# A change to a kernel

A Trainium2 kernel in raw Bass. Each change is traced through the code before it is run; then its result is given, and at the end why.

## The inputs

From the reference program:

~~~python
D_MODEL = 1024
BATCH = 1
SEQ = 512
DEPTH = 2
DEC_BATCH = 8
DEC_SEQ = 8
PAST_LEN = 256
PAGE_SIZE = 128
D_ATTN = D_MODEL // 2
ATTN_HEAD_DIM = 64
N_ATTN_HEADS = D_ATTN // ATTN_HEAD_DIM
ATTN_SCALE = ATTN_HEAD_DIM ** -0.5
D_REC = D_MODEL - D_ATTN
REC_EXPAND = 128
N_REC_HEADS = D_REC // REC_EXPAND
REC_DV = D_REC // N_REC_HEADS
REC_CHUNK = 64
D_FF = 4 * D_MODEL
DILATED_PATTERNS = ((128, 1), (512, 4), (2048, 16))
MAX_WINDOW = max(w for w, _ in DILATED_PATTERNS)
BAND_BLOCK = 128
NUM_BUCKETS = 32
MAX_DISTANCE = MAX_WINDOW
RMS_EPS = 1e-6
NEG_INF = -1e30
MIN_FORGET = 1e-30
IN_COLS = 4 * D_REC + 3 * D_ATTN
kernel_name = "hymba_hgrn2_dilated_swa_decoder_step"
_drawn_inputs = setup_inputs
def setup_inputs(seed: int = 0) -> dict:
    key = jax.random.key(seed)
    ks = jax.random.split(key, 18)
    f32 = jnp.float32
    nrm = lambda k, shape, scale: scale * jax.random.normal(k, shape, f32)
    win = min(MAX_WINDOW, PAST_LEN)
    return {
        "x_prompt": nrm(ks[0], (BATCH, SEQ, D_MODEL), 1.0),
        "x_sample": nrm(ks[1], (DEC_BATCH, DEC_SEQ, D_MODEL), 1.0),
        "state_hgrn": nrm(ks[2], (DEPTH, DEC_BATCH, N_REC_HEADS, REC_EXPAND, REC_DV), 0.5),
        "cache_k": nrm(ks[3], (DEPTH, DEC_BATCH, win, N_ATTN_HEADS, ATTN_HEAD_DIM), 1.0),
        "cache_v": nrm(ks[4], (DEPTH, DEC_BATCH, win, N_ATTN_HEADS, ATTN_HEAD_DIM), 1.0),
        "rel_bias": nrm(ks[5], (NUM_BUCKETS, N_ATTN_HEADS), 0.5),
        "lb_raw": nrm(ks[6], (DEPTH, D_REC), 0.5),
        "w_in": nrm(ks[7], (DEPTH, D_MODEL, IN_COLS), D_MODEL ** -0.5),
        "w_out": nrm(ks[8], (DEPTH, D_MODEL, D_MODEL), D_MODEL ** -0.5),
        "w_up": nrm(ks[9], (DEPTH, D_MODEL, D_FF), D_MODEL ** -0.5),
        "w_down": nrm(ks[10], (DEPTH, D_FF, D_MODEL), D_FF ** -0.5),
        "g_mix_pre": 1.0 + nrm(ks[11], (DEPTH, D_MODEL), 0.02),
        "g_mix_post": 1.0 + nrm(ks[12], (DEPTH, D_MODEL), 0.02),
        "g_mlp_pre": 1.0 + nrm(ks[13], (DEPTH, D_MODEL), 0.02),
        "g_mlp_post": 1.0 + nrm(ks[14], (DEPTH, D_MODEL), 0.02),
        "g_rec_out": 1.0 + nrm(ks[15], (DEPTH, D_REC), 0.02),
        "g_attn_out": 1.0 + nrm(ks[16], (DEPTH, D_ATTN), 0.02),
    }
def setup_inputs(seed=0):
    import zlib
    import numpy as np
    out = dict(_drawn_inputs(seed))
    spreads = {}
    factors = {'g_mix_post': 3.021,
     'g_mlp_pre': 3.179,
     'g_mlp_post': 9.603,
     'g_rec_out': 18.788,
     'g_attn_out': 10.838}
    for name, (base, spread) in spreads.items():
        noise = np.random.default_rng([zlib.crc32(name.encode()), seed]).standard_normal(out[name].shape)
        drawn = base * np.exp(spread * noise) if base else spread * noise
        out[name] = __import__('jax').numpy.asarray(drawn.astype(out[name].dtype))
    for name, factor in factors.items():
        out[name] = (out[name] * factor).astype(out[name].dtype)
    return out
~~~

## The kernel

This version passes the check below. Parts that the changes do not touch are left out, as marked.

~~~python
from collections import namedtuple
from contextlib import ExitStack
import numpy as np
import concourse.bass as bass
from concourse import mybir
F32 = mybir.dt.float32
F32R = mybir.dt.float32r
U8 = mybir.dt.uint8
ALU = mybir.AluOpType
ACT = mybir.ActivationFunctionType
AX = mybir.AxisListType
P = 128
DEPTH, D, FF = 2, 1024, 4096
TP, NB, TB = 512, 8, 8
TS = NB * TB
TT = TP + TS
KC = D // P
HR, HA, DH = 4, 8, 64
HP = HA // 2
PAST = 256
# ... lines 21 to 26 stand in the diff
N_PAR = 4 * KC + HR + HP
NQ = 4
LEVELS, S_LEVELS = 8, 4
BLOCKS = 100
RING = 4
WIDE = (320, 256)
FIRST = (0, 320)
PRO = (64, 0)
TILES = (((64, P), (192, P), (0, TS)), ((0, P), (P, P)))
Out = namedtuple("Out", "n l ph i kind h k tile loads last ev evn")
# ... lines 37 to 41 left out
def phases():
    i_units = []
    for h in range(2):
        units = []
        for kind in ORDER[h]:
            o = KINDS.index(kind)
            if kind in ("I", "V"):
                for pair in range(2):
                    units.append(((4 * o + 2 * pair, 4 * o + 2 * pair + 1),
                                  [(kind, h, pair, t) for t in range(len(TILES[h]))]))
# ... lines 52 to 60 left out
    seq = [("IA", i_units[0]), ("IB", i_units[1][:cut]), ("OA", o_units(0)), ("IB", i_units[1][cut:])]
# ... lines 62 to 70 left out
def schedule():
    outs, loads, lo_on, count = [], [], [], {"a": 0, "d": 0}
    for l in range(DEPTH):
        at = {}
        for ph, units in phases():
            for blocks, made in units:
                mine = tuple(range(len(loads), len(loads) + len(blocks)))
                loads += [l * BLOCKS + b for b in blocks]
                for j, (kind, h, k, tile) in enumerate(made):
# ... lines 80 to 85 left out
def steps_at():
    at = {}
    def put(ph, i, *step):
        at.setdefault((ph, i), []).append(step)
    put("IA", 1, "norm_sum", 3, 1)
    for p in range(6):
        put("IA", 1 + p, "post", 3, 1, p)
    put("IA", 8, "norm_sum", 0, 1)
    for p in range(5):
        put("IA", 9 + p, "pre", 0, 1, p)
    for lv in range(LEVELS):
        for g in range(2):
            put("IA", 9 + 2 * lv + g, "lev", 0, lv, g)
    put("IA", 18, "bias_in", 0, 0)
    put("IA", 18, "bias_in", 0, 1)
    put("IA", 25, "state_in", 0)
# ... lines 102 to 108 stand in the diff
    put("IA", 28, "v_store", 0)
    span = [("IA", i) for i in range(32)] + [("IB", i) for i in range(IB_CUT)]
    for u in range(8):
        put(*span[26 + u], "pv", 0, u)
        put(*span[25 + u], "pt", 0, u)
        put(*span[24 + u], "sc", 0, u)
    put("IA", 26, "bias_in", 0, 2)
    put("IA", 28, "bias_in", 0, 3)
    put("IB", 0, "upd", 0)
    put("IB", 0, "state_in", 1)
    put("IB", 0, "vc_in", 0)
    put("IB", 1, "v_t")
# ... lines 121 to 131 stand in the diff
        put("IB", 4 + 2 * p, "s_pv", p)
        put("IB", 3 + 2 * p, "s_pt", p)
        put("IB", 2 + 2 * p, "s_div", p)
        put("IB", 1 + 2 * p, "s_sc", p)
        if p + 1 < HP:
            put("IB", 1 + 2 * p, "kc_in", p + 1)
            put("IB", 1 + 2 * p, "kc_own", p + 1)
# ... lines 139 to 144 stand in the diff
    put("IB", 16, "a_spr", 0, 1)
    for lv in range(LEVELS):
        for g in range(2):
            i = 10 + max(0, 2 * lv + g - 1)
            put(*(("IB", i) if i < IB_CUT else ("OA", i - IB_CUT)), "lev", 1, lv, g)
    put("OA", 7, "k_t", 1)
    put("IB", 18, "upd", 1)
    put("IB", 18, "norm_sum", 1, 0)
# ... lines 153 to 162 left out
    put("IB", 25, "r_sum", 1)
    put("IB", 27, "r_spr", 1, 0)
    put("U0A", 0, "r_spr", 1, 1)
    put("U0A", 0, "state_out")
    span = [("U0A", i) for i in range(8)] + [("D0A", i) for i in range(8)]
    for u in range(8):
        put(*span[3 + u], "pv", 1, u)
        put(*span[2 + u], "pt", 1, u)
        put(*span[1 + u], "sc", 1, u)
    put("U0A", 3, "bias_in", 1, 2)
    put("U0A", 5, "bias_in", 1, 3)
    put("D0A", 3, "a_sq", 1)
    put("D0A", 4, "a_sum", 1)
    put("D0A", 6, "a_spr", 1, 0)
    put("D0A", 7, "a_spr", 1, 1)
# ... lines 178 to 190 left out
def steps_of(at, o):
# ... lines 192 to 207 left out
    if o.l == 0 and o.ph == "IA":
# ... lines 209 to 225 left out
def rel_buckets(dist):
    exact = NBUCKET // 2
    d = np.maximum(dist, exact).astype(np.float32)
    large = exact + (np.log(d / exact) / np.float32(np.log(MAXDIST / exact)) * (NBUCKET - exact)).astype(np.int32)
    return np.where(dist < exact, dist, np.minimum(large, NBUCKET - 1))
def constants():
    eye = np.eye(P, dtype=np.float32)
    row = np.arange(P)
    sums = (row[:, None] // DH == np.arange(32)[None] % 2)
    spread = (row[:, None] % 32 == np.arange(P)[None] // DH)
    seq_of_tok = (row % TS // TB)[:, None] == np.arange(NB)[None]
    pair, seq, head, tok = row // 32, row // 16 % 2, row // TB % 2, row % TB
    head_of_row = head[:, None] == np.arange(2)[None]
# ... lines 239 to 245 stand in the diff
        h = 1 << (lv - 1)
        t = r // h * 2 * h + h + r % h
        masks.append((s // (2 * h) == t // (2 * h)) & (s // h % 2 == 0))
    masks = np.stack(masks, 1).astype(np.uint8)
    dist = 511 - np.arange(NREL)
    count = sum(((dist >= 0) & (dist % d == 0) & (dist <= w)).astype(int) for w, d in WINDOWS)
    rel = np.zeros((NBUCKET + 1, NREL), np.float32)
    rel[rel_buckets(np.maximum(dist, 0)), np.arange(NREL)] = 8.0 * (count > 0)
    rel[NBUCKET] = np.where(count > 0, 8.0 * np.log(np.maximum(count, 1)), NEG)
    return cst, masks, rel
# ... lines 256 to 263 left out
def build(nc, xT, w, par, lbr, relb, s0, kcT, vc, cst_d, msk_d, rel_d, yT, sp_o, kT_o, v_o, ss_o, rel_row, rel_scr):
    ctx = ExitStack()
    at = [1152]
    def place(name, shape, dt=F32, offset=None):
        size = int(np.prod(shape[1:])) * (1 if dt == U8 else 4)
        if offset is None:
            offset = at[0]
            at[0] += (size + 31) // 32 * 32
        return nc.alloc_sbuf_tensor_at(name, list(shape), dt, offset=offset)
# ... lines 273 to 277 left out
    hh, hl, reg, key, vt, va = [], [], [], [], [], []
    for h in range(2):
        n = WIDE[h]
        for tiles, starts, name, shape, dt in ((hh, o_hh, "h_high", [P, KC, n], F32R), (hl, o_hl, "h_rest", [P, KC, n], F32R),
                                               (reg, o_reg, "reg", [P, 24, n], F32), (key, o_key, "key", [P, HP, n], F32),
                                               (vt, o_vt, "v_tok", [P, 3 - h, 512], F32),
# ... lines 284 to 286 left out
            if tiles is vt and h:
                at[0] += 4 * HP * TB
    o_f = at[0]
    at[0] += 4096
    f2 = [place(f"f_tot2_{h}", [P, HR, WIDE[h] // 2], offset=o_f) for h in range(2)]
    f4 = [place(f"f_tot4_{h}", [P, HR, WIDE[h] // 4], offset=o_f + 8 * WIDE[h]) for h in range(2)]
    f_small = [[place(f"f_tot{8 << i}_{h}", [P, HR, (WIDE[h] if i == 0 else 256) // (8 << i)]) for i in range(5)]
               for h in range(2)]
    states = place("states", [P, HR, 3, P])
    kts = place("ks_tok", [P, HR // 2 * P])
# ... lines 297 to 307 stand in the diff
    ts_new = place("ts_new", [P, HP * (TS + 2 * TB)])
    prm = place("prm", [P, DEPTH, N_PAR])
    lb = place("lb", [P, DEPTH, HR])
    lbc = place("lbc", [P, 2, HR])
    lbi = place("lb_inv", [P, DEPTH, HR])
    eps = place("eps", [P, 1])
    mx = place("mx", [P, 16])
    den = place("den", [P, 2 * HA])
    den2 = place("den2", [P, 2 * HA])
    rn = place("head_norm", [P, WIDE[0]])
    assert at[0] <= 229344, at[0]
    ident = cst[:, 0:P]
    head_spread = cst[:, P:2 * P]
    seq_mask = cst[:, 256:264]
# ... lines 322 to 327 stand in the diff
    qq = [reg[h][:, 4:8, :] for h in range(2)]
    qa = [reg[h][:, 8:12, :] for h in range(2)]
    gg = [reg[h][:, 12:16, :] for h in range(2)]
    kb = [reg[h][:, 16:20, :] for h in range(2)]
    sc = [place(f"sc{h}", [P, HR, 256], offset=part(h, 20)) for h in range(2)]
    scs = place("scs", [P, HR // 2, TS], offset=part(0, 20) + 4096)
    acc = [reg[h][:, 0:8, :] for h in range(2)]
    uh = [place(f"u_high{h}", [P, KC, WIDE[h]], F32R, offset=part(h, 8)) for h in range(2)]
    ul = [place(f"u_rest{h}", [P, KC, WIDE[h]], F32R, offset=part(h, 16)) for h in range(2)]
    o_raw, o_sq, ao = fz, qq, qa
    kt = [place("k_tok0", [P, HR, 2, P], offset=part(1, 20)), place("k_tok1", [P, HR, 2, P], offset=part(0, 16))]
    a_sq = [place(f"att_sq{h}", [P, HP, WIDE[h]], offset=o_vt[h]) for h in range(2)]
    s_in = [place(f"s_in{a}", [P, NB, P], offset=o)
            for a, o in enumerate((o_f, o_hh[0], part(1, 12), part(1, 20)))]
    v_exp = place("v_exp", [P, NB, P], offset=o_hl[0])
    kc = [place(f"kc{s}", [P, HP, PAST + TB], offset=o) for s, o in enumerate((part(0, 16), o_vt[1]))]
    vcs = [[place(f"vc{i}{s}", [P, 2, 512], offset=o) for s, o in enumerate(two)]
           for i, two in enumerate(((o_hh[0] + 16 * WIDE[0], o_hl[0] + 16 * WIDE[0]), (o_va[1], part(1, 8))))]
    mo = [place(f"mo{i}", [P, 2, P], offset=o_key[1] + 2048 * i) for i in range(2)]
    prob = [place("prob0", [P, 2, 256], offset=o_key[1]), place("prob1", [P, 2, 512], offset=o_hh[1] + 4096)]
    pt = [place("prob_t0", [P, 2, 256], offset=o_key[1] + 2048), place("prob_t1", [P, 2, 512], offset=o_hl[1] + 4096)]
    bias = [[place(f"bias0_{s}", [P, 2, 256], offset=o_va[1] + 2048 * s) for s in range(2)],
            [place(f"bias1_{s}", [P, 2, 512], offset=o) for s, o in enumerate((o_vt[0], o_f))]]
    rel_sb = place("rel_sb", [P, NREL], offset=o_key[1])
    rel_r = place("rel_r", [P, NREL], offset=o_vt[1])
    rel_l = place("rel_l", [P, HA], offset=o_vt[1] + 4 * NREL)
    ps = ctx.enter_context(nc.psum_tensor("ps", [P, 8, 512], F32))
# ... lines 355 to 361 stand in the diff
             "ss_done", "ss_max", "sp_exp", "sp_norm", "sp_t", "spt_there", "spv_done", "mo_set", "sel_done", "so_there",
             "a_sq", "a_den", "a_ms", "a_root", "a_inv", "a_spr", "a_scaled", "a_hi", "a_lo",
             "sq", "ssq", "n_ms", "n_root", "n_inv", "nap", "x_even", "x_odd", "h_hi", "h_even", "h_odd",
             "u_sq", "u_set", "dv", "st_out", "k_out", "v_out", "y_out"]
    S = {n: ctx.enter_context(nc.semaphore(n)) for n in names}
    outs, loads = schedule()
    at_slot = steps_at()
# ... lines 369 to 371 left out
    for o in outs:
        free_at[o.n] = o.last
        for v in o.last:
# ... lines 375 to 387 left out
    def pro(h, c=None):
        return slice(PRO[h], PRO[h] + 256) if c is None else slice(PRO[h] + c * P, PRO[h] + c * P + P)
    def tot(h, lv):
        return (fz[h], f2[h][:], f4[h][:])[lv] if lv < 3 else f_small[h][lv - 3][:]
    def level_of(h, lv, g):
# ... lines 393 to 395 left out
        cols = slice(0, WIDE[h]) if all_ else pro(h)
        src = tot(h, lv - 1)
        skip = TS // 8 if lv == 4 and h == 0 else 0
        f = src[:, 2 * g:2 * g + 2, skip:skip + 2 * n].rearrange("p a (n two) -> p a n two", two=2)
        return s, n, cols, f
    heads = [slice(2 * g, 2 * g + 2) for g in range(2)]
    with nc.Block() as block:
        @block.sync
        def _(sp):
# ... lines 405 to 410 left out
            for v in range(RING):
                load(v)
                if v == 0:
                    sp.dma_start(cst[:], cst_d).then_inc(S["c_in"], 16)
# ... lines 415 to 430 left out
            def rel_tab(l, n):
                b, h = n // HA, n % HA
                rows = slice(32 * (h // 2) + 16 * b + TB * (h % 2), 32 * (h // 2) + 16 * b + TB * (h % 2) + TB)
                if n == 0:
                    sp.wait_ge(S["tab_in"], 16)
                sp.dma_start(ts_cache[rows, :], bass.AP(rel_scr, h * NREL + 255, [[HA * NREL - 1, TB], [1, PAST]]))\
# ... lines 437 to 440 left out
            def state_in(l, a):
                sp.wait_ge(S["blk"], by[l, "IA", 25 if a in (0, 2) else 31].n + 1)
# ... lines 443 to 449 left out
                sp.dma_start(s_in[a][:].rearrange("p b v -> p (b v)"),
                             s0[l * HR + a:l * HR + a + 1].rearrange("o p b v -> p (o b v)")).then_inc(S[f"s0_in{a}"], 16)
            def s_upd(l, q):
                if q % 2 == 0:
                    return
                sp.wait_ge(S["s_new"], 8 * l + 2 * q + 2)
                for a in (q // 2, q // 2 + 2):
                    sp.dma_start(ss_o[l * HR + a:l * HR + a + 1].rearrange("o p b v -> p (o b v)"),
                                 s_in[a][:].rearrange("p b v -> p (b v)")).then_inc(S[f"s_out{q // 2}"], 16)
# ... lines 459 to 477 left out
            def kc_in(l, p):
                if p:
                    sp.wait_ge(S["ss_done"], HP * l + p)
                else:
                    sp.wait_ge(S["k_t"], 4 * l + 2)
# ... lines 483 to 485 left out
            def vc_in(l, p):
                if p > 1:
                    sp.wait_ge(S["spv_done"], HP * l + p - 1)
                else:
                    sp.wait_ge(S["blk"], by[l, "IA", 31].n + 1)
# ... lines 491 to 500 left out
            def v_store(l, h):
# ... lines 502 to 505 left out
                if h == 0:
                    sp.dma_start(v_o[l:l + 1, TP:TT, :].rearrange("o p n -> p (o n)"), va[0][0:TS, 2, :]).then_inc(S["v_out"], 16)
# ... lines 508 to 530 left out
        def _(pool):
# ... lines 532 to 542 left out
            def lev(l, h, lv, g):
# ... lines 544 to 547 left out
                if lv == 1:
                    if h and g == 0:
                        pool.wait_ge(S["s_out0"], 32 * l + 32)
# ... lines 551 to 557 left out
            def wide(l, i):
                if i == 0:
                    pool.wait_ge(S["v_there"], l + 1)
                    pool.wait_ge(*evicted(l, "I", 0, 1, 2))
                else:
                    pool.wait_ge(S["su_done"], 4 * l + 2)
                V.tensor_tensor(v_exp[:], vt[0][:, 2, i * P:i * P + P].unsqueeze(1).broadcast_to([P, NB, P]),
                                seq_mask.unsqueeze(2).broadcast_to([P, NB, P]), ALU.mult).then_inc(S["v_wide"], 1)
            def s_upd(l, q):
                if q == 1:
                    wide(l, 1)
            def kc_own(l, p):
                if p:
                    pool.wait_ge(S["ss_done"], HP * l + p)
                else:
                    pool.wait_ge(S["k_t"], 4 * l + 2)
                    pool.wait_ge(*evicted(l, "K", 0, HP - 1))
                for s in range(2):
                    c = TB * (2 * p + s)
                    V.tensor_copy(kc[s][:, :, PAST:PAST + TB], key[0][:, :, c:c + TB]).then_inc(S["k_own"], 1)
            def r_spr(l, h, g):
# ... lines 579 to 582 left out
            def a_spr(l, h, g):
# ... lines 584 to 594 left out
        def _(act):
            A = nc.scalar
            def high(v):
                act.wait_ge(S[f"w_in{v % RING}"], 16 * (v // RING + 1))
                A.activation(whi[:, v % RING], raw[:, v % RING], ACT.Copy).then_inc(S["w_hi"], 1)
            def square(m, c, src, n):
# ... lines 601 to 604 left out
                A.activation(sqs[:, c % 2, 0:n], src, ACT.Square).then_inc(S["sq"], 1)
# ... lines 606 to 612 left out
            def norm_sum(l, k, h):
# ... lines 614 to 617 left out
                A.activation(every[:, 0:WIDE[h]], ps[:, 7, 0:WIDE[h]], ACT.Sqrt, bias=eps[:], scale=1.0 / D)\
# ... lines 619 to 628 left out
            def pre(l, k, h, p):
# ... lines 630 to 632 left out
                for c in (2 * p, 2 * p + 1):
                    act.wait_ge(S["nap"], 8 * m + c + 1)
                    A.activation(hh[h][:, c, :], acc[h][:, c, :], ACT.Copy).then_inc(S["h_hi"], 1)
# ... lines 636 to 638 left out
            def evict(o):
# ... lines 640 to 642 left out
                if o.kind == "F":
                    A.activation(kb[o.h][:, o.k, :], src, ACT.Sigmoid, scale=-1.0)
                    A.activation(fz[o.h][:, o.k, :], src, ACT.Sigmoid).then_inc(S["ev_a"], 1)
                elif o.kind in ("Q", "G", "U"):
# ... lines 647 to 649 left out
                    if o.kind == "U":
                        A.activation(tmp[:, s, 0:n], src, ACT.Relu).then_inc(S["ev_a"], 1)
                        ups[0] += 1
                        uses[s] = (S["u_sq"], ups[0])
                    else:
                        A.activation(tmp[:, s, 0:n], src, ACT.Sigmoid).then_inc(S["gate"], 1)
                        gates[0] += 1
                        uses[s] = (S["ev_d"], o.evn)
                elif o.kind in ("I", "V"):
# ... lines 659 to 661 left out
                    dst = (vt if o.kind == "I" else va)[o.h]
                    A.activation(dst[0:rows, o.tile, 256 * o.k:256 * o.k + 256], ps[0:rows, o.n % GEMM_BANKS, 0:256],
                                 ACT.Copy).then_inc(S["ev_a"], 1)
                elif o.kind == "QA":
                    A.activation(qa[o.h][:, o.k, :], src, ACT.Copy).then_inc(S["ev_a"], 1)
                elif o.kind == "K":
                    if o.l and o.k == 0:
                        act.wait_ge(S["k_out"], 32 * o.l)
                    A.activation(key[o.h][:, o.k, :], src, ACT.Copy).then_inc(S["ev_a"], 1)
                elif o.kind == "O":
                    square(norm_no(o.l, 1, o.h), o.k, src, n)
                    A.activation(acc[o.h][:, o.k, :], src, ACT.Copy).then_inc(S["ev_a"], 1)
            def after(o):
                n = WIDE[o.h]
                if o.kind == "U":
# ... lines 677 to 681 left out
                    A.activation(tmp[:, 2 + k % 2, 0:n], tmp[:, s, 0:n], ACT.Square)
                    A.activation(uh[o.h][:, o.k, :], tmp[:, s, 0:n], ACT.Square).then_inc(S["u_sq"], 1)
                elif o.kind == "D" and o.tile == NQ - 1:
                    act.wait_ge(S["ev_d"], o.evn)
                    square(norm_no(o.l, 3, o.h), o.k, acc[o.h][:, o.k, :], n)
            def k_t(l, h):
                for g in range(2):
                    act.wait_ge(S["k_t"], 4 * l + 2 * h + g + 1)
                    A.activation(kt[h][:, heads[g]], ps[:, 3 + g, :].rearrange("p (a c n) -> p a c n", a=2, c=2), ACT.Copy)\
                        .then_inc(S["k_there"], 1)
                    if g == 1 and h == 0:
# ... lines 693 to 708 stand in the diff
            def r_sum(l, h):
                n = WIDE[h]
                act.wait_ge(S["r_ms"], 2 * l + h + 1)
                if l or h:
                    act.wait_ge(S["a_spr"], 8 * l + 4 * h)
                A.activation(rn[:, 0:n], ps[:, 2, 0:n], ACT.Sqrt, bias=eps[:], scale=1.0 / P).then_inc(S["r_root"], 1)
            def r_spr(l, h, g):
                k = 4 * l + 2 * h + g
                act.wait_ge(S["r_scaled"], k + 1)
                if g == 0:
                    if h == 0:
                        act.wait_ge(S["s_out1"], 32 * l + 32)
                    else:
                        act.wait_ge(S["blk"], by[l, "IB", 27].n + 1)
                A.activation(hh[h][:, heads[g], :], o_sq[h][:, heads[g], :], ACT.Copy).then_inc(S["r_hi"], 1)
            def sc_(l, h, u):
# ... lines 725 to 728 left out
                for s in range(2):
                    ins = A.activation(prob[h][:, s, 0:k], prob[h][:, s, 0:k], ACT.Exp, bias=mx[:, 4 + o + s:5 + o + s],
                                       scale=0.125, accum_out=den[:, c + s:c + s + 1])
                ins.then_inc(S["p_exp"], 1)
            def pt_(l, h, u):
# ... lines 734 to 739 left out
                A.activation(pt[h][:, :, 0:k], src, ACT.Copy).then_inc(S["pt_there"], 1)
            def pv(l, h, u):
# ... lines 742 to 744 left out
                A.activation(ao[h][:, u // 2, pro(h, u % 2)], src, ACT.Copy).then_inc(S["ao_there"], 1)
            def s_sc(l, p):
                act.wait_ge(S["ss_max"], 4 * (HP * l + p) + 4)
                A.activation(ps_s[:], ps_s[:], ACT.Exp, bias=mx[:, 1:2], scale=0.125,
                             accum_out=mx[:, 2:3]).then_inc(S["sp_exp"], 1)
            def s_pt(l, p):
                act.wait_ge(S["sp_t"], HP * l + p + 1)
                A.activation(pts[:, 0:2 * P], ps[:, 6, 0:256], ACT.Copy)
                A.activation(pts[0:TS, 2 * P:3 * P], ps[0:TS, 6, 256:384], ACT.Copy).then_inc(S["spt_there"], 1)
            def s_sel(l, p):
                act.wait_ge(S["sel_done"], HP * l + p + 1)
                A.activation(ao[0][:, :, 16 * p:16 * p + 16], ps[:, 7, 0:64].rearrange("p (j t) -> p j t", j=HP), ACT.Copy)\
                    .then_inc(S["so_there"], 1)
            def a_sq_(l, h):
# ... lines 759 to 761 left out
                A.activation(a_sq[h][:], ao[h], ACT.Square).then_inc(S["a_sq"], 1)
            def a_sum(l, h):
                act.wait_ge(S["a_ms"], 2 * l + h + 1)
                act.wait_ge(S["r_spr"], 8 * l + 4 * h + 4)
                if h == 0:
                    A.activation(rn[:, 0:TS], ps[:, 2, 0:TS], ACT.Sqrt, bias=eps[:], scale=1.0 / DH)
                A.activation(rn[:, pro(h)], ps[:, 2, pro(h)], ACT.Sqrt, scale=1.0 / DH).then_inc(S["a_root"], 1)
            def a_spr(l, h, g):
                k = 4 * l + 2 * h + g
                act.wait_ge(S["a_scaled"], 2 * k + 2)
                A.activation(hh[h][:, HR + 2 * g:HR + 2 * g + 2, :], a_sq[h][:, heads[g], :], ACT.Copy).then_inc(S["a_hi"], 1)
# ... lines 773 to 775 left out
            high(0)
            norm_sum(0, 0, 0)
            high(1)
            for p in range(4):
                pre(0, 0, 0, p)
            high(2)
            high(3)
# ... lines 783 to 790 stand in the diff
                if o.kind == "U":
                    after(o)
                for v in free_at[o.n]:
                    if v + RING < n_loads:
                        act.wait_ge(S["blk"], o.n + 1)
                        high(v + RING)
                if o.kind == "D":
# ... lines 798 to 800 left out
        def _(pe):
            held = {}
            def take(*keys):
                for k in keys:
                    if k in held:
                        pe.wait_ge(*held[k])
            def gemm(o):
# ... lines 808 to 811 left out
                take(bank)
                hi, lo = (uh[h], ul[h]) if o.kind == "D" else (hh[h], hl[h])
                slot = o.loads[0] % RING
                for c in range(KC):
                    if (o.ph, o.i) in ready:
                        ready[o.ph, o.i](o, c)
                    for i, (wt, xt) in enumerate(((wlo, hi), (whi, lo), (whi, hi))):
                        flags = dict(start=(c == 0 and i == 0), stop=(c == KC - 1 and i == 2))
                        if o.kind in ("I", "V"):
                            t0, rows = TILES[h][o.tile]
                            last = pe.matmul(ps[0:rows, bank, 0:256].rearrange("p (s n) -> p s n", s=2),
                                             xt[:, c, t0:t0 + rows], wt[:, slot:slot + 2, c, :], **flags)
                        else:
                            last = pe.matmul(ps[:, bank, 0:n], wt[:, slot, c, :], xt[:, c, :], **flags)
                last.then_inc(S["blk"], 1)
                held[bank] = (S["ev_" + o.ev], o.evn)
# ... lines 828 to 831 left out
            def mixed(o, c):
                pe.wait_ge(S["r_lo" if c < HR else "a_lo"], 4 * o.l + 2 * o.h + c % 4 // 2 + 1)
# ... lines 834 to 839 left out
            ready = {("IA", 0): normed, ("IB", 0): normed, ("OA", 0): mixed, ("OB", 0): mixed, ("U0A", 0): normed,
                     ("U0B", 0): normed, ("D0A", 0): upped, ("D0B", 0): upped, ("D1A", 0): upped, ("D1B", 0): upped,
                     ("D2", 0): upped, ("D2", 1): upped, ("D3A", 0): upped, ("D3B", 0): upped}
            def norm_sum(l, k, h):
                m = norm_no(l, k, h)
                pe.wait_ge(S["ssq"], 7 * m + 7)
                take(7)
                pe.matmul(ps[:, 7, 0:WIDE[h]], ones[:], ssq[:, 0:WIDE[h]], start=True, stop=True).then_inc(S["n_ms"], 1)
                held[7] = (S["n_root"], m + 1)
            def rel(l):
                pe.wait_ge(S["c_in"], 64)
                pe.wait_ge(S["one_set"], 3)
                for n, cols in enumerate((slice(0, 512), slice(512, NREL))):
                    pe.matmul(ps[0:HA, 5 + n, 0:cols.stop - cols.start], rel_l[0:NBUCKET + 1, :],
                              rel_r[0:NBUCKET + 1, cols], start=True, stop=True).then_inc(S["rel_mm"], 1)
                    held[5 + n] = (S["rel_cp"], n + 1)
            def lev(l, h, lv, g):
# ... lines 857 to 866 left out
                take(bank)
# ... lines 868 to 873 left out
                for i in range(2):
                    a = 2 * g + i
                    for c in range(2):
                        o0 = (2 * i + c) * n
                        last = pe.matmul(to(ps[:, bank, o0:o0 + n]), kb[h][:, a, pro(h, c)], right(qq[h][:, a, pro(h, c)]),
                                         start=True, stop=True)
                if h == 0 and lv < S_LEVELS:
                    n = n // 2
                    take(5 + g)
                    held[5 + g] = (S["q_up"], 16 * k + 2 * lv + g + 1)
                    for i in range(2):
                        a, o0 = 2 * g + i, i * n
                        last = pe.matmul(to(ps[TS * g:TS * g + TS, 5 + g, o0:o0 + n]), kb[0][:, a, 0:TS], right(qq[0][:, a, 0:TS]),
                                         start=True, stop=True)
                last.then_inc(S["lv"], 1)
                held[bank] = (S["q_up"], 16 * k + 2 * lv + g + 1)
            def k_t(l, h):
                k = 2 * l + h
                for g in range(2):
                    pe.wait_ge(S["k_up"], 14 * k + 12 + g + 1)
                    take(3 + g)
                    for i in range(2):
                        for c in range(2):
                            o0 = (2 * i + c) * P
                            last = pe.transpose(ps[:, 3 + g, o0:o0 + P], kb[h][:, 2 * g + i, pro(h, c)], ident)
                    n = 5 * l + 3 * h + g + 1
                    held[3 + g] = (S["k_there"], n)
                    if g == 1 and h == 0:
                        take(2)
                        for a in range(HR):
                            r, o0 = TS * (a // 2), a % 2 * P
                            last = pe.matmul(ps[r:r + TS, 2, o0:o0 + P], kb[0][:, a, 0:TS], ident, start=True, stop=True)
                        held[2] = (S["k_there"], 5 * l + 3)
                    last.then_inc(S["k_t"], 1)
            def upd(l, h):
                for g in range(2):
                    pe.wait_ge(S["k_there"], 5 * l + 3 * h + g + 1)
                    take(3 + g)
                    for i in range(2):
                        a = 2 * g + i
                        for c in range(2):
                            o0 = (2 * i + c) * P
                            last = pe.matmul(ps[:, 3 + g, o0:o0 + P], kt[h][:, a, c, :], vt[h][:, c, a * P:a * P + P],
                                             start=True, stop=True)
                    last.then_inc(S["u_done"], 1)
                    held[3 + g] = (S["st_done"], 8 * l + 4 * h + 2 * g + 2)
            def out(l, h):
                k = 2 * l + h
                for g in range(2):
                    pe.wait_ge(S["q_up"], 16 * k + 14 + g + 1)
                    pe.wait_ge(S["st_done"], 8 * l + 4 * h + 2 * g + 2)
                    take(3 + g)
                    for i in range(2):
                        a = 2 * g + i
                        for c in range(2):
                            o0 = (2 * i + c) * P
                            prev = 2 * h + c - 1
                            last = pe.matmul(ps[:, 3 + g, o0:o0 + P], vt[h][:, c, a * P:a * P + P],
                                             sc[h][:, a, c * P:c * P + P], start=True, stop=(prev < 0))
                            if prev >= 0:
                                last = pe.matmul(ps[:, 3 + g, o0:o0 + P], states[:, a, prev % 3, :],
                                                 qq[h][:, a, pro(h, c)], start=False, stop=True)
                    last.then_inc(S["o_done"], 1)
# ... lines 937 to 965 stand in the diff
                for m in range(2):
                    r = slice(TS * m, TS * m + TS)
                    last = pe.matmul(ps[:, 3 + m, :].rearrange("p (b v) -> p b v", b=4), kts[r, i * P:i * P + P],
# ... lines 969 to 976 stand in the diff
                for a in range(HR):
                    last = pe.matmul(ps[32 * a:32 * a + 32, 2, 0:WIDE[h]], ones[:, 0:32], o_sq[h][:, a, :], start=True, stop=True)
                last.then_inc(S["r_ms"], 1)
                held[2] = (S["r_root"], 2 * l + h + 1)
            def r_spr(l, h, g):
                pe.wait_ge(S["r_inv"], 2 * l + h + 1)
                take(3, 4)
                for i in range(2):
                    a = 2 * g + i
                    pe.matmul(ps[:, 3 + i, 0:WIDE[h]], ones[32 * a:32 * a + 1, :], rn[32 * a:32 * a + 1, 0:WIDE[h]],
                              start=True, stop=True).then_inc(S["r_spr"], 1)
                    held[3 + i] = (S["r_mul"], 8 * l + 4 * h + a + 1)
            def sc_(l, h, u):
# ... lines 990 to 993 left out
                take(5, 6)
                spans = [(0, min(i + 1, 2), key[0], 64)] + ([(2, i - 1, key[1], 0)] if i >= 2 else [])
                for b0, nb, src, c0 in spans:
                    for s in range(2):
                        r = slice(DH * s, DH * s + DH)
                        last = pe.matmul(ps[:, 5 + s, b0 * P:(b0 + nb) * P], qa[h][r, j, pro(h, u % 2)],
                                         src[r, j, c0:c0 + nb * P], start=True, stop=True)
                last.then_inc(S["s_done"], 1)
                held[5], held[6] = (S["s_max"], 3 * n + 1), (S["s_max"], 3 * n + 2)
            def pt_(l, h, u):
                n, i = unit(l, h, u), 2 * h + u % 2
                pe.wait_ge(S["p_exp"], n + 1)
                take(7) if h == 0 else take(3, 4)
                for s in range(2):
                    for j in range(i + 1):
                        dst = ps[:, 7, (s * (i + 1) + j) * P:(s * (i + 1) + j + 1) * P] if h == 0 else \
                            ps[:, 3 + s, j * P:j * P + P]
                        last = pe.transpose(dst, prob[h][:, s, j * P:j * P + P], ident)
                last.then_inc(S["p_t"], 1)
                for b in ((7,) if h == 0 else (3, 4)):
                    held[b] = (S["pt_there"], n + 1)
            def pv(l, h, u):
# ... lines 1016 to 1019 left out
                take(2 if h == 0 else 7)
                bank, c0 = (2 if h == 0 else 7), 0
                for j in range(i + 1):
                    for s in range(2):
                        a = 2 * jj + s
                        last = pe.matmul(ps[DH * s:DH * s + DH, bank, c0:c0 + P], va[j // 2][:, j % 2, a * DH:a * DH + DH],
                                         pt[h][:, s, j * P:j * P + P], start=(j == 0), stop=(j == i))
                last.then_inc(S["pv_done"], 1)
                held[bank] = (S["ao_there"], n + 1)
            def s_sc(l, p):
                n = HP * l + p
                pe.wait_ge(S["qb"], n + 1)
                take(5)
# ... lines 1033 to 1035 left out
                pe.wait_ge(S["k_own"], 2 * n + 2)
                for s in range(2):
                    for j in range(HP):
                        last = pe.matmul(ps[32 * j:32 * j + 32, 5, 0:PAST + TB], q[:, s, j, :], kc[s][:, j, :],
                                         start=(s == 0), stop=(s == 1))
                last.then_inc(S["ss_done"], 1)
                held[5] = (S["ss_max"], 4 * n + 2)
            def s_pt(l, p):
                n = HP * l + p
                pe.wait_ge(S["sp_norm"], n + 1)
                take(6)
                for k2 in range(2):
                    pe.transpose(ps[:, 6, k2 * P:k2 * P + P], ps_s[:, k2 * P:k2 * P + P], ident)
                pe.transpose(ps[0:TS, 6, 256:384], ps_s[:, PAST:PAST + TS], ident).then_inc(S["sp_t"], 1)
                held[6] = (S["spt_there"], n + 1)
            def s_pv(l, p):
# ... lines 1052 to 1055 left out
                take(7)
                for s in range(2):
# ... lines 1058 to 1062 left out
                    for j in range(HP):
                        q0 = 2 * P + 32 * j
                        last = pe.matmul(ps[32 * j:32 * j + 32, 7, P * s:P * s + P], pts[0:TS, q0:q0 + 32],
                                         va[0][0:TS, 2, P * j:P * j + P], start=False, stop=True)
                last.then_inc(S["spv_done"], 1)
                held[7] = (S["mo_set"], n + 1)
            def s_sel(l, p):
                n = HP * l + p
                pe.wait_ge(S["mo_set"], n + 1)
                take(7)
                for s in range(2):
                    dst = ps[:, 7, 0:TS].rearrange("p (j s t) -> p j s t", j=HP, s=2)[:, :, s, :]
                    last = pe.matmul(dst, mo[p % 2][:, s, :], tok_sel[s].rearrange("p (j t) -> p j t", j=HP), start=True, stop=True)
                last.then_inc(S["sel_done"], 1)
                held[7] = (S["so_there"], n + 1)
            def a_sum(l, h):
                pe.wait_ge(S["a_sq"], 2 * l + h + 1)
                pe.wait_ge(S["a_den"], 2 * l + h + 1)
                take(2)
                for j in range(HP):
                    pe.matmul(ps[32 * j:32 * j + 32, 2, 0:WIDE[h]], head_sum, a_sq[h][:, j, :], start=True, stop=False,
                              skip_group_check=True)
                for c in range(2):
                    for j in range(HP):
                        c0 = HA * c + 2 * j
                        last = pe.matmul(ps[32 * j:32 * j + 2, 2, pro(h, c)], den2[:, c0:c0 + 2], ident,
                                         start=False, stop=(c == 1), skip_group_check=True)
                last.then_inc(S["a_ms"], 1)
                held[2] = (S["a_root"], 2 * l + h + 1)
            def a_spr(l, h, g):
                pe.wait_ge(S["a_inv"], 2 * l + h + 1)
                take(5, 6)
                for i in range(2):
                    j = 2 * g + i
                    r = slice(32 * j, 32 * j + 2)
                    pe.matmul(ps[:, 5 + i, 0:WIDE[h]], head_spread[r, :], rn[r, 0:WIDE[h]], start=True, stop=True)\
                        .then_inc(S["a_spr"], 1)
                    held[5 + i] = (S["a_scaled"], 8 * l + 4 * h + 2 * g + i + 1)
# ... lines 1101 to 1108 stand in the diff
        @block.vector
        def _(dve):
            V = nc.vector
            own = Steps(dve, S["dv"])
            def rest(v):
                dve.wait_ge(S["w_hi"], v + 1)
                V.tensor_tensor(wlo[:, v % RING], raw[:, v % RING], whi[:, v % RING].bitcast(F32),
                                ALU.subtract).then_inc(S["w_lo_d"], 1)
# ... lines 1117 to 1134 left out
            def post(l, k, h, p):
# ... lines 1136 to 1138 left out
                cols = slice(FIRST[h], FIRST[h] + n)
# ... lines 1140 to 1153 left out
            def pre(l, k, h, p):
                m, n = norm_no(l, k, h), WIDE[h]
                gain = prm[:, l, KC * k:KC * k + KC]
                cols = slice(FIRST[h], FIRST[h] + n)
# ... lines 1158 to 1172 left out
            def evict(o):
                n = WIDE[o.h]
                src = ps[:, o.n % GEMM_BANKS, 0:n]
                if o.kind in ("Q", "G"):
                    n_gate[0] += 1
                    if o.kind == "G" and o.h and o.k == 0:
                        dve.wait_ge(S["s_out0"], 32 * o.l + 32)
                    dve.wait_ge(S["gate"], n_gate[0])
                    dst = (qq if o.kind == "Q" else gg)[o.h][:, o.k, :]
# ... lines 1182 to 1240 left out
            def lev(l, h, lv, g):
# ... lines 1242 to 1247 left out
                if lv == 0:
                    if h and g == 0:
                        dve.wait_ge(S["s_out1"], 32 * l + 32)
# ... lines 1251 to 1275 left out
            def upd(l, h):
                for a in range(HR):
                    g, o0 = a // 2, a % 2 * 256
# ... lines 1279 to 1298 left out
            def s_upd(l, q):
                i, half = q // 2, q % 2
                dve.wait_ge(S["su_done"], 4 * l + q + 1)
                for m, a in enumerate((i, i + 2)):
                    s = s_in[a][:, 4 * half:4 * half + 4, :]
                    V.tensor_tensor(s, s, f_small[0][0][:, a, 4 * half:4 * half + 4].unsqueeze(2).broadcast_to([P, 4, P]), ALU.mult)\
                        .then_inc(S["s_dec"], 1)
                for m, a in enumerate((i, i + 2)):
                    n = 8 * l + 2 * q + m + 1
                    s = s_in[a][:, 4 * half:4 * half + 4, :]
                    dve.wait_ge(S["s_dec"], n)
                    V.tensor_tensor(s, s, ps[:, 3 + m, :].rearrange("p (b v) -> p b v", b=4), ALU.add).then_inc(S["s_new"], 1)
            def r_sum(l, h):
# ... lines 1312 to 1314 left out
            def r_spr(l, h, g):
                gain = prm[:, l, 4 * KC:4 * KC + HR]
                k = 4 * l + 2 * h + g
                for i in range(2):
                    a = 2 * g + i
                    dve.wait_ge(S["r_spr"], 2 * k + i + 1)
# ... lines 1321 to 1323 left out
                if g == 0:
                    dve.wait_ge(*evicted(l, "G", h, HR - 1))
# ... lines 1326 to 1340 left out
            def sc_(l, h, u):
# ... lines 1342 to 1355 left out
            def s_sc(l, p):
# ... lines 1357 to 1375 left out
            def s_pv(l, p):
# ... lines 1377 to 1385 left out
            def a_sq_(l, h):
# ... lines 1387 to 1390 left out
            def a_sum(l, h):
# ... lines 1392 to 1394 left out
            def a_spr(l, h, g):
                gain = prm[:, l, 4 * KC + HR:4 * KC + HR + HP]
                for i in range(2):
                    j = 2 * g + i
                    n = 8 * l + 4 * h + j
                    dve.wait_ge(S["a_spr"], n + 1)
# ... lines 1401 to 1410 left out
            V.tensor_tensor(lb[:], lb[:], lbc[:, 0:1, :].broadcast_to([P, DEPTH, HR]), ALU.subtract).then_inc(S["lb_set"], 1)
# ... lines 1412 to 1423 left out
def kernel(x_prompt, x_sample, state_hgrn, cache_k, cache_v, rel_bias, lb_raw, w_in, w_out, w_up, w_down,
# ... lines 1425 to 1442 left out
    cst, masks, rel = constants()
# ... lines 1444 to 1472 left out
~~~

## The check

Each version is built for the chip and then run in the instruction-level simulator with its race detector on. The run must end, and the outputs must be finite and agree with the reference within bounds. A version can fail by a data race, a semaphore race, a deadlock, NaN or inf, wrong values, a read of memory that it has not written, or a refusal by the build. The simulator fills memory that was never written with NaN and refuses most reads of bytes that still belong to an earlier tile.

## Change 1, to the kernel above

~~~diff
--- before.py
+++ after.py
@@ -21,6 +21,7 @@
 NEG = -1.0e30
 EPS = 1.0e-6
 MIN_FORGET = 1.0e-30
+S_HEADS = (0, 2, 1, 3)
 WINDOWS = ((128, 1), (512, 4), (2048, 16))
 NBUCKET, MAXDIST = 32, 2048
 NREL = 640
@@ -102,7 +103,7 @@
     put("IA", 25, "state_in", 2)
     put("IA", 20, "q_big", 0)
     put("IA", 20, "k_store", 0)
-    put("IA", 26, "k_t", 0)
+    put("IA", 25, "k_t", 0)
     put("IA", 26, "q_big", 1)
     put("IA", 27, "kc_in", 0)
     put("IA", 27, "kc_own", 0)
@@ -121,11 +122,10 @@
     put("IB", 2, "wide", 0)
     put("IB", 1, "state_in", 3)
     put("IB", 2, "out", 0)
-    for q in range(4):
-        put("IB", 3 + q, "s_upd", q)
-    put("IB", 7, "r_sum", 0)
-    put("IB", 8, "r_spr", 0, 0)
-    put("IB", 9, "r_spr", 0, 1)
+    for e in range(HR):
+        put("IB", 2 + e, "s_rd", e)
+        put("IB", 3 + e, "s_upd", e)
+        put("IB", 3 + e, "s_o", e)
     put("IB", 0, "vc_in", 1)
     for p in range(HP):
         put("IB", 5 + 2 * p, "s_sel", p)
@@ -139,6 +139,9 @@
         if p + 2 < HP:
             put("IB", 4 + 2 * p, "vc_in", p + 2)
             put("IB", 2 + 2 * p, "q_big", p + 2)
+    put("IB", 7, "r_sum", 0)
+    put("IB", 8, "r_spr", 0, 0)
+    put("IB", 9, "r_spr", 0, 1)
     put("IB", 12, "a_sq", 0)
     put("IB", 13, "a_sum", 0)
     put("IB", 15, "a_spr", 0, 0)
@@ -239,7 +242,8 @@
     col = np.arange(HP * TB)[None]
     tok_of_row = (pair[:, None] == col // TB) & (tok[:, None] == col % TB)
     tok_of_row = np.concatenate([tok_of_row & (seq == i)[:, None] for i in range(2)], 1)
-    cst = np.concatenate([eye, spread, seq_of_tok, sums, tok_of_row, head_of_row], 1).astype(np.float32)
+    own_token = (row[:, None] % 32 == np.arange(32)[None]) & (pair[:, None] == np.arange(32)[None] // TB)
+    cst = np.concatenate([eye, spread, seq_of_tok, sums, tok_of_row, head_of_row, own_token], 1).astype(np.float32)
     s, r = np.arange(P)[:, None], np.arange(P // 2)[None]
     masks = []
     for lv in range(1, LEVELS):
@@ -297,11 +301,12 @@
     qbig = place("qbig", [P, 2, 2, HP, 32])
     ps_s = place("probs_s", [P, PAST + TS])
     pts = place("probs_st", [P, 3 * P])
+    s_tok = place("s_tok", [P, 2 * P])
     sqs = place("squares", [P, 2, WIDE[0]])
     ssq = place("square_sum", [P, WIDE[0]])
     every = place("norm_every", [P, WIDE[0]])
     tmp = place("tmp", [P, 4, WIDE[0]])
-    cst = place("cst", [P, 362])
+    cst = place("cst", [P, 394])
     ones = place("ones", [P, P])
     masks = place("masks", [P, LEVELS - 1, P // 2], U8)
     ts_cache = place("ts_cache", [P, PAST])
@@ -322,6 +327,7 @@
     head_sum = cst[:, 264:296]
     tok_sel = [cst[:, 296 + 32 * i:328 + 32 * i] for i in range(2)]
     head_mask = cst[:, 360:362]
+    own_token = cst[:, 362:394]
     def part(h, first):
         return o_reg[h] + 4 * WIDE[h] * first
     fz = [reg[h][:, 0:4, :] for h in range(2)]
@@ -355,7 +361,7 @@
     names = ["x_part0", "x_part1", "x_part2", "x_part3", "x_in1", "c_in", "l_in", "p_in", "one_set", "lb_set", "lb_exp", "rel_mm", "rel_cp", "row_in", "tab_in",
              "ts_in", "w_in0", "w_in1", "w_in2", "w_in3", "w_hi", "w_lo_p", "w_lo_d", "blk", "ev_a", "ev_d",
              "f_set", "gate", "lv", "q_up", "k_up", "k_t", "k_there", "u_done", "st_done", "o_done", "o_there",
-             "v_wide", "su_done", "s_dec", "s_new", "s0_in0", "s0_in1", "s0_in2", "s0_in3", "s_out0", "s_out1", "v_t", "v_there", "k_own", "own_done",
+             "v_wide", "su_done", "s_dec", "s_new", "s0_in0", "s0_in1", "s0_in2", "s0_in3", "s_out0", "s_out1", "v_t", "v_there", "k_own", "own_done", "s_rd", "tok_there", "s_o",
              "r_ms", "r_root", "r_inv", "r_spr", "r_mul", "r_scaled", "r_hi", "r_lo",
              "qb", "s_done", "s_max", "p_exp", "p_t", "pt_there", "pv_done", "ao_there",
              "b_in00", "b_in01", "b_in10", "b_in11", "kc_in0", "kc_in1", "vc_in00", "vc_in01", "vc_in10", "vc_in11",
@@ -693,16 +699,19 @@
                         A.activation(kts[:], ps[:, 2, 0:2 * P], ACT.Copy).then_inc(S["k_there"], 1)
             def v_t(l):
                 act.wait_ge(S["v_t"], l + 1)
-                A.activation(vt[0][TS:P, 2, 0:2 * P], ps[TS:P, 2, 0:2 * P], ACT.Copy).then_inc(S["v_there"], 1)
+                A.activation(vt[0][TS:P, 2, 0:2 * P], ps[TS:P, 6, 0:2 * P], ACT.Copy).then_inc(S["v_there"], 1)
             def out(l, h):
                 for g in range(2):
                     act.wait_ge(S["o_done"], 4 * l + 2 * h + g + 1)
                     src = ps[:, 3 + g, :].rearrange("p (a t) -> p a t", a=2)
                     A.activation(o_raw[h][:, heads[g], pro(h)], src, ACT.Copy)
                     A.activation(o_sq[h][:, heads[g], pro(h)], src, ACT.Square).then_inc(S["o_there"], 1)
-            def s_upd(l, q):
-                if q == 3:
-                    act.wait_ge(S["su_done"], 4 * l + 4)
+            def s_rd(l, e):
+                act.wait_ge(S["s_rd"], HR * l + e + 1)
+                A.activation(s_tok[:], ps[:, 2, 256:512], ACT.Copy).then_inc(S["tok_there"], 1)
+            def s_o(l, e):
+                if e == HR - 1:
+                    act.wait_ge(S["s_o"], HR * l + HR)
                     src = ps[:, 2, 0:256].rearrange("p (a t) -> p a t", a=HR)
                     A.activation(o_raw[0][:, :, 0:TS], src, ACT.Copy)
                     A.activation(o_sq[0][:, :, 0:TS], src, ACT.Square).then_inc(S["o_there"], 1)
@@ -783,8 +792,8 @@
             act.wait_ge(S["lb_set"], 2)
             A.activation(lb[:], lb[:], ACT.Exp).then_inc(S["lb_exp"], 1)
             table = {"x_sq": x_sq, "norm_sum": norm_sum, "post": post, "pre": pre, "k_t": k_t, "v_t": v_t, "out": out,
-                     "s_upd": s_upd, "r_sum": r_sum, "r_spr": r_spr, "sc": sc_, "pt": pt_, "pv": pv, "s_sc": s_sc, "s_pt": s_pt,
-                     "s_sel": s_sel, "a_sq": a_sq_, "a_sum": a_sum, "a_spr": a_spr}
+                     "s_rd": s_rd, "s_o": s_o, "r_sum": r_sum, "r_spr": r_spr, "sc": sc_, "pt": pt_, "pv": pv, "s_sc": s_sc,
+                     "s_pt": s_pt, "s_sel": s_sel, "a_sq": a_sq_, "a_sum": a_sum, "a_spr": a_spr}
             for o in outs:
                 if o.kind != "D":
                     evict(o)
@@ -937,29 +946,38 @@
                     held[3 + g] = (S["o_there"], 5 * l + 3 * h + g + 1)
             def v_t(l):
                 pe.wait_ge(*evicted(l, "I", 0, 1, 2))
+                take(6)
+                pe.matmul(ps[TS:P, 6, 0:2 * P], ident[0:TS, 0:TS], vt[0][0:TS, 2, 2 * P:4 * P], start=True, stop=True)\
+                    .then_inc(S["v_t"], 1)
+                held[6] = (S["v_there"], l + 1)
+            def s_rd(l, e):
+                a = S_HEADS[e]
+                pe.wait_ge(S[f"s0_in{a}"], 16 * (l + 1))
                 take(2)
-                pe.matmul(ps[TS:P, 2, 0:2 * P], ident[0:TS, 0:TS], vt[0][0:TS, 2, 2 * P:4 * P], start=True, stop=True)\
-                    .then_inc(S["v_t"], 1)
-                held[2] = (S["v_there"], l + 1)
+                for g in range(2):
+                    for i in range(4):
+                        last = pe.matmul(ps[32 * i:32 * i + 32, 2, 256 + P * g:256 + P * g + P], qq[0][:, a, 32 * g:32 * g + 32],
+                                         s_in[a][:, 4 * g + i, :], start=True, stop=True)
+                last.then_inc(S["s_rd"], 1)
+                held[2] = (S["tok_there"], HR * l + e + 1)
+            def s_o(l, e):
+                a = S_HEADS[e]
+                r = slice(TS * (a // 2), TS * (a // 2) + TS)
+                take(2)
+                if e:
+                    pe.wait_ge(S["own_done"], HR * l + e)
+                pe.matmul(ps[:, 2, a * TS:a * TS + TS], vt[0][r, 2, a % 2 * P:a % 2 * P + P], scs[r, a % 2, :],
+                          start=True, stop=False, skip_group_check=True).then_inc(S["own_done"], 1)
+                for g in range(2):
+                    o0 = a * TS + 32 * g
+                    last = pe.matmul(ps[:, 2, o0:o0 + 32], s_tok[:, P * g:P * g + P], own_token, start=False, stop=True,
+                                     skip_group_check=True)
+                last.then_inc(S["s_o"], 1)
+                held[2] = (S["o_there"], 5 * l + 3)
+                if e < HR - 1:
+                    held.pop(2)
             def s_upd(l, q):
                 i, half = q // 2, q % 2
-                pair = (i, i + 2)
-                if half == 0:
-                    for a in pair:
-                        pe.wait_ge(S[f"s0_in{a}"], 16 * (l + 1))
-                    take(2)
-                    held.pop(2, None)
-                for m, a in enumerate(pair):
-                    if half == 0:
-                        r = slice(TS * m, TS * m + TS)
-                        if m or i:
-                            pe.wait_ge(S["own_done"], 4 * l + 2 * i + m)
-                        pe.matmul(ps[:, 2, a * TS:a * TS + TS], vt[0][r, 2, i * P:i * P + P], scs[r, i, :],
-                                  start=(m == 0), stop=False, skip_group_check=True).then_inc(S["own_done"], 1)
-                    for b in range(4 * half, 4 * half + 4):
-                        c = b * TB
-                        pe.matmul(ps[:, 2, a * TS + c:a * TS + c + TB], s_in[a][:, b, :], qq[0][:, a, c:c + TB],
-                                  start=False, stop=(b == NB - 1), skip_group_check=True)
                 pe.wait_ge(S["v_wide"], 2 * l + i + 1)
                 pe.wait_ge(S["k_there"], 5 * l + 3)
                 take(3, 4)
@@ -969,8 +987,6 @@
                                      v_exp[r, 4 * half:4 * half + 4, :], start=True, stop=True)
                     held[3 + m] = (S["s_new"], 8 * l + 2 * q + m + 1)
                 last.then_inc(S["su_done"], 1)
-                if q == 3:
-                    held[2] = (S["o_there"], 5 * l + 3)
             def r_sum(l, h):
                 pe.wait_ge(S["o_there"], 5 * l + (3 if h == 0 else 5))
                 take(2)
@@ -1101,8 +1117,8 @@
             pe.wait_ge(S["one_set"], 2)
             norm_sum(0, 0, 0)
             table = {"norm_sum": norm_sum, "rel": rel, "lev": lev, "k_t": k_t, "v_t": v_t, "upd": upd, "out": out,
-                     "s_upd": s_upd, "r_sum": r_sum, "r_spr": r_spr, "sc": sc_, "pt": pt_, "pv": pv, "s_sc": s_sc, "s_pt": s_pt,
-                     "s_pv": s_pv, "s_sel": s_sel, "a_sum": a_sum, "a_spr": a_spr}
+                     "s_rd": s_rd, "s_o": s_o, "s_upd": s_upd, "r_sum": r_sum, "r_spr": r_spr, "sc": sc_, "pt": pt_, "pv": pv,
+                     "s_sc": s_sc, "s_pt": s_pt, "s_pv": s_pv, "s_sel": s_sel, "a_sum": a_sum, "a_spr": a_spr}
             for o in outs:
                 gemm(o)
                 steps(o, table)
~~~

### Trace

1. The diff in order.
- `S_HEADS = (0, 2, 1, 3)` fixes the head order for two new steps.
- `k_t` for half 0 moves from IA 26 to IA 25 (banks 3, 4, 2; `kt[0]`, `kts`).
- The loop over `e` puts `s_rd` at IB 2+e, then `s_upd` and `s_o` at IB 3+e. `r_sum` and `r_spr` move later in the list but keep slots IB 7, 8, 9.
- `own_token`, 32 columns, joins `cst`, which grows from 362 to 394. `s_tok` [P, 256] is new.
- Semaphores `s_rd`, `tok_there`, `s_o` are new.
- ACT: `v_t` reads bank 6; `s_rd` copies bank 2 columns 256:512 to `s_tok`; `s_o` at e=3 does the copy once done at q=3.
- PE: `v_t` writes bank 6; `s_rd` and `s_o` replace the bank 2 half of `s_upd`; `held[2]` moves with them.
- Both tables gain the new names.

2. Constants. The columns are 128+128+8+32+64+2 = 362, and `own_token` takes 362:394, which matches the new `place`. For row 32i+r the mask is 1 when r = c and i = c // 8. Rows of `s_tok` block g hold, at row 32i+r, token 32g+r against sequence 4g+i. Column c therefore picks row 32(c//8)+c: token 32g+c with sequence 4g+c//8. Example g=1, c=17: i=2, sequence 6, token 49, and 49//8 = 6. The arithmetic is right.

3. Space. Growth is 1024 bytes for `s_tok` and 1600−1472 = 128 for `cst`, 1152 in all. Lines 273 to 277 are left out, so the total cannot be formed. The sum does not decide.

4. Operand legality. `s_rd` has K=128, a stationary operand of 32 columns, output partitions 32i:32i+32 and a 128-column output; the start partitions 0, 32, 64, 96 are column tile positions named by the Trainium skill's tensor engine page. `s_o` writes 128 partitions by 64 columns, then by 32 columns twice. `ident[0:TS,0:TS]` with output at 64:128 is as before, in another bank. These close.

5. Accumulation bits in bank 2. `s_o(0)` starts head 0 columns 0:64 with `start=True`, then adds to 0:32 and 32:64 with `start=False`. `s_rd(1)` then uses `start=True` in the same bank. Does that lose a partial sum? The skill's PSUM page says such a start clears the bits of the bank but not the data. Head 0 is complete by then, since both additions come before `s_rd(1)` on PE. In each later trip `s_rd(e)` also lies before the `start=True` of `s_o(e)`. Nothing is left half-summed, so the question closes.

6. Bank 2 handover. `s_rd(0)` at IB 2 does `take(2)`; the last `pv` of half 0 is u=7 at span[33] = IB 1, with `held[2] = (S["ao_there"], n + 1)`. `s_rd` then sets `tok_there` to 4l+e+1, and `s_o(e)` does `take(2)` before writing and before reading `s_tok`. `held.pop(2)` for e<3 leaves `s_rd(e+1)` with no wait, but no ACT read of columns 0:256 comes until `s_o` reaches 4l+4. After e=3, `held[2]` is `o_there` 5l+3, which `r_sum` at IB 7 takes. `s_tok` is rewritten only after `s_rd` e+2, a PE increment behind the reads of `s_o(e)`. This closes.

7. `v_there`. The old `take(2)` in `s_upd` covered `v_there`; now `held[6]` has it. `s_o(1)` reads `vt[0]` rows 64:128. Who orders that after the ACT copy? `s_upd(0)` on PE waits `pe.wait_ge(S["v_wide"], 2 * l + i + 1)`, and Pool's `wide(l, 0)` waits `v_there` l+1 before making that increment. `s_upd(0)` precedes `s_o(1)`. Closed by that chain.

8. `k_t` at IA 25. The last `lev` of half 0 is lv=7, g=1 at IA 9+14+1 = 24, and `k_t` waits `k_up`. Its bank 2 product is held by `k_there` 5l+3, and `pv(0)` at IA 26 takes bank 2. This closes as well.

9. Order inside the slots, from `put`, which appends. Trip e=0 gives IB 2: `s_rd 0`; IB 3: `s_upd 0`, `s_o 0`. Trip e=1 appends IB 3: `s_rd 1`; IB 4: `s_upd 1`, `s_o 1`. Trip e=2: IB 4: `s_rd 2`; IB 5: `s_upd 2`, `s_o 2`. Trip e=3: IB 5: `s_rd 3`; IB 6: `s_upd 3`, `s_o 3`. The PE order is thus rd0, upd0, o0, rd1, upd1, o1, rd2, upd2, o2, rd3, upd3, o3. The body of `steps_of` is partly left out; the lists as printed have this order.

10. Which `s_in` does each touch? `s_rd(e)` reads all eight sequences of `s_in[S_HEADS[e]]`: rd0 head 0, rd1 head 2, rd2 head 1, rd3 head 3. DVE `s_upd(q)` with i=q//2 writes both `for m, a in enumerate((i, i + 2))`, half q%2. For q=0 that is `s_in[0][:, 0:4]` and `s_in[2][:, 0:4]`, multiplied in place by the decay and then given the update. Its only gate before the decay is `dve.wait_ge(S["su_done"], 4 * l + q + 1)`, value 1 at l=0.

11. Is rd1 ordered against that decay? PE raises `su_done` to 1 at the end of upd0. It then runs `s_o(0)`, which waits for `tok_there`: an ACT copy gated only by `s_rd` 1. Then rd1 waits `pe.wait_ge(S[f"s0_in{a}"], 16 * (l + 1))`, long met by the load of head 2, and `take(2)` finds nothing since `held.pop(2)` ran. No `s_dec` or `s_new` wait stands on PE before rd1. DVE is free from `su_done` = 1 to write `s_in[2]`, sequences 0 to 3, while PE reads `s_in[2][:, i, :]` at g=0. Neither side waits for the other.

12. In the old text, the PE reads for both heads of the pair came before `last.then_inc(S["su_done"], 1)` in the same step, so that increment covered them. The new text covers rd0 (head 0) that way, but not head 2. The middle trip, rd2, reads head 1 before upd2, so it is safe. The last, rd3, reads head 3 after upd2, whose `su_done` = 3 lets DVE decay `s_in[1]` and `s_in[3]`, first halves: the same fault again. On a schedule where DVE wins, the output would also read decayed state.

13. Other waits. Stores of `s_in` follow `s_new` 8l+4 for heads 0 and 2, after rd1 has been issued and passed by upd1. Pool's `wide(1)` waits `su_done` 4l+2 as before. No cycle appears: PE's new `tok_there` waits reach ACT steps whose own gates are earlier PE increments.

14. Weighing. Values, banks and new semaphores hold. The unordered pair is the DVE decay of `s_in[2]` first half in `s_upd(0)` against the PE read of the same bytes in `s_rd(1)`, on every schedule and in both layers, repeated for `s_in[3]`. The race detector should meet it before any comparison of values. Forecast: a data race in SBUF.

Verdict before the run: it fails with a data race (chance of passing: 5 in 100).

### Result

The version failed with a data race.

~~~text
RaceCondition: Single-core race (core 0)
WRITE(s_in2_116) without proper synchronization with prior op READ(s_in2_116) which is PE instruction #1067, but this WRITE is only synchronized with PE instructions through #1063.
Prior Instruction I-6083 :  PE Matmult wait:S[s0_in2]>=16 out=[dt.float32@ps_set+1280:[[4096, 32], [1, 128]]] in=[dt.float32@s_in2_116_set:[[1024, 128], [1, 128]], dt.float32@reg0_55_set+1920:[[7680, 128], [1, 32]]] start_tensor_calc=True stop_tensor_calc=True tile_size=(128, 32) tile_position=(0, 0) 
Current Instruction I-18167 : DVE TensorTensor out=[dt.float32@s_in2_116_set:[[1024, 128], [1, 512]]] in=[dt.float32@s_in2_116_set:[[1024, 128], [1, 512]], dt.float32@f_tot8_0_69_set+80:[[160, 128], [1, 4], [0, 128]]] op=AluOpType.mult  update:S[s_dec]++1
~~~

## Trying a fix

Steps 10 to 12 found this. The write is the decay of `s_in[2]`; PE #1067 is the first matmul of `s_rd(1)`, three after #1063, the end of `s_upd(0)` (`s_o(0)` lies between). DVE must wait for both reads of a pair, also for `s_in[3]`.

~~~diff
--- before.py
+++ after.py
@@ -1316,4 +1316,5 @@
                 i, half = q // 2, q % 2
                 dve.wait_ge(S["su_done"], 4 * l + q + 1)
+                dve.wait_ge(S["s_rd"], HR * l + 2 * i + 2)
                 for m, a in enumerate((i, i + 2)):
                     s = s_in[a][:, 4 * half:4 * half + 4, :]
~~~

With i=0 the wait counts `s_rd(0)` and `s_rd(1)`, heads 0 and 2; with i=1 it counts heads 1 and 3 too. On PE, `s_rd(1)` precedes `s_upd(1)` and `s_rd(3)` precedes `s_upd(3)`, the first steps that need the delayed `s_new`, so no cycle shows. Stores, which wait for `s_new`, inherit the order. The remaining risk is a later fault hidden by this stop, in left-out lines or in the mixed starts of bank 2. A pass is likely. Chance of passing: 86 in 100.

The patched version passed the check.

The run confirms the wait as a cure in the simulator for both pairs; the patched version was not run on a chip. One count in the try is off: `s_rd(1)` is not "three after #1063", since 1067 − 1063 is 4 and the three matmuls lie between. Head 0's decay now also waits for head 2's read, and head 1's for head 3's, which the race does not require. By the printed lines, a wait for `HR * l + 2 * i + m + 1` inside the first `for m, a` loop would be enough; that version was not run.

## Why change 1 failed

A write that follows another engine's read of the same bytes needs a semaphore that is raised after the read; the Trainium skill's overview page says that engines synchronise only through semaphores.

Before the change, each `s_upd` on PE read both heads' half ahead of its own `su_done`, and that increment protected the same DVE lines.

A chip would be exposed too: nothing stops DVE from decaying the state before PE reads it. That harm is not run.

The trace in hindsight. The forecast was right. Step 11 decided it, on the order listed in step 9 and the DVE gate quoted in step 10. Step 9 relied on `steps_of`, partly left out; the instruction numbers in the message agree with its order. The second site in step 12, `s_rd(3)` against the decay of `s_in[3]`, was not reported, since the run stopped at the first; by the printed lines it is real, and the patched version closes it with the same wait. Step 3 left the space total open; the build reached simulation with that growth, so it fits. The accumulation and hand-over reasoning in steps 5 to 7 is unchanged by the patch, and the patched version passed in the simulator.

To carry over. When reads are split out of a step whose final increment also released an in-place writer on another engine, list every buffer that writer touches and check that each moved read still comes before that increment, or that the writer waits, directly or through a chain, for some increment that is ordered after the read. Here that holds for each head of the pair.
